# A change to a kernel

A Trainium2 kernel in raw Bass. Each change is traced through the code before it is run; then its result is given, and at the end why.

## The inputs

From the reference program:

~~~python
D_MODEL = 1024
BATCH = 1
SEQ = 512
DEPTH = 2
HEAD_DIM = 64
N_MEM = 256
MEM_HEADS = 4
CROSS_WIDTH = MEM_HEADS * HEAD_DIM
MIX_WIDTH = 12 * HEAD_DIM
ATTN_WIDTH = MIX_WIDTH + CROSS_WIDTH
EPS = 1e-6
NEG = -1e30
MLA_HEADS = 12
MLA_Q_RANK = 384
MLA_KV_RANK = 256
MLA_NOPE = 64
MLA_ROPE = 32
MLA_V = 64
MLA_QK = MLA_NOPE + MLA_ROPE
ROPE_THETA = 10000.0
Q_BLOCK = 128
MLA_IN = MLA_Q_RANK + MLA_KV_RANK + MLA_ROPE + CROSS_WIDTH
SWA_Q_HEADS = 12
SWA_KV_HEADS = 4
SWA_GROUP = SWA_Q_HEADS // SWA_KV_HEADS
WINDOW = 128
SWA_IN = (SWA_Q_HEADS + 2 * SWA_KV_HEADS) * HEAD_DIM + CROSS_WIDTH
D_FF = 4 * D_MODEL
N_MLA_LAYERS = (DEPTH + 1) // 2
N_SWA_LAYERS = DEPTH // 2
DEPTH_2 = 1
CONV_WIDTH_A = D_MODEL // 2
CONV_K = 3
N_HEADS = 8
N_KV_GROUPS = 2
HEADS_PER_GROUP = N_HEADS // N_KV_GROUPS
ATTN_WIDTH_2 = N_HEADS * HEAD_DIM
KV_WIDTH = N_KV_GROUPS * HEAD_DIM
CMP_BLOCK = 32
CMP_STRIDE = 16
SEL_BLOCK = 64
N_SEL = 16
WINDOW_2 = 512
N_NSA_BRANCH = 3
D_FF_2 = 2816
def setup_inputs(seed=0):
    out = dict(first_inputs(seed))
    for name, value in second_inputs(seed + 1).items():
        if name != "x":
            out[name + "_2"] = value
    return out
def setup_inputs(seed=0):
    import zlib
    import numpy as np
    out = dict(_drawn_inputs(seed))
    spreads = {}
    factors = {'attn_norm_g': 5.722,
     'mem_norm_g': 8.0,
     'mla_q_norm_g': 8.0,
     'mla_kv_norm_g': 8.0,
     'swa_sinks': 21.64,
     'norm1_g_2': 3.039,
     'q_norm_g_2': 31.841,
     'k_norm_g_2': 32.543,
     'cmp_k_pe_2': 23.021,
     'cmp_v_pe_2': 31.632,
     'norm2_g_2': 14.154,
     'ffn_conv_b_2': 20.921}
    for name, (base, spread) in spreads.items():
        noise = np.random.default_rng([zlib.crc32(name.encode()), seed]).standard_normal(out[name].shape)
        drawn = base * np.exp(spread * noise) if base else spread * noise
        out[name] = __import__('jax').numpy.asarray(drawn.astype(out[name].dtype))
    for name, factor in factors.items():
        out[name] = (out[name] * factor).astype(out[name].dtype)
    return out
~~~

## The kernel

This version passes the check below. Parts that the changes do not touch are left out, as marked.

~~~python
import itertools
import math
from contextlib import ExitStack
import numpy as np
import concourse.bass as bass
from concourse import mybir
F32 = mybir.dt.float32
F32R = mybir.dt.float32r
I32 = mybir.dt.int32
ALU = mybir.AluOpType
ACT = mybir.ActivationFunctionType
AXX = mybir.AxisListType.X
P = 128
S = 512
NT = S // P
D = 1024
KD = D // P
# ... lines 18 to 20 left out
HD = 64
NH = 12
MH = 4
ROPE = 32
QK = HD + ROPE
KQ, KKV = 3, 2
NROPE, FIRST_Q, MEM1 = NH * ROPE // P, 10, 8
NKV = 4
NH2 = 8
NG = 2
# ... lines 31 to 33 left out
NCH = 4
FF2 = 22
FF2P = 24
RING = 4
# ... lines 38 to 53 stand in the diff
GATE_AT += [41, 42, 43, 44, 46, 47, 48, 50] + [53 + k for k in range(8)]
MERGE_AT = (63, 64, 65, 66, 67, 69, 70, 71)
UPT = 8
TW = UPT * P
# ... lines 58 to 64 left out
def columns(sizes):
    at, out = 0, {}
# ... lines 67 to 74 left out
GAIN, NGAIN = columns([
# ... lines 76 to 78 left out
class Plan:
    def __init__(self):
        self.steps, self.tile0, self.out0 = {}, {}, {}
        self.tiles = self.outs = 0
    def stage(self, name, tiles, outs, steps):
        self.tile0[name], self.out0[name] = self.tiles, self.outs
        self.steps[name] = [(self.tiles + t, c, w, k, self.outs + o) for t, c, w, k, o in steps]
        self.tiles += tiles
        self.outs += outs
    def count_marks(self):
        every = [s for steps in self.steps.values() for s in steps]
        last_tile, last_out, first_out = {}, {}, {}
        for i, (t, _, _, _, o) in enumerate(every):
# ... lines 92 to 98 left out
        at = 0
        for name, steps in self.steps.items():
# ... lines 101 to 104 left out
def by_output(n_out, n_k, n_kp=None):
    n_kp = n_kp or n_k
    return [((m * n_kp + k) // UPT, (m * n_kp + k) % UPT * P, P, k, m) for m in range(n_out) for k in range(n_k)]
# ... lines 108 to 112 left out
def make_plan():
    p = Plan()
    p.stage("in0", 8, 8, by_output(8, KD))
    layer = by_output(2, KD) + shift(by_tokens(KD, 2 * P, 2, 4), 2, 2)
    values = [(0, k * S, S, k, b) for b in range(NT) for k in range(KKV)]
    p.stage("mem", 9, MEM1 + 4, layer + shift(values, 4, 4) + shift(layer, 5, MEM1))
    up = by_output(6, KKV)
    up += [(1, 4 * P + k * 256, 256, k, 6 + b) for b in range(NT) for k in range(KKV)]
    up += shift(by_output(NROPE + NH // 2, KQ), 2, FIRST_Q)
    p.stage("up0", 6, FIRST_Q + NROPE + NH // 2, up)
# ... lines 123 to 129 stand in the diff
    p.stage("mlp1", 64, 64, mlp)
    width = 2 * P + NGATE
    p.stage("in2", 23, 24, by_output(8, KD) + shift(by_output(12, KD), 8, CHANNELS)
            + [(20 + k // 3, k % 3 * width, width, k, LAST_V - NT + 1 + b) for b in range(NT) for k in range(KD)])
    p.stage("gates", 2 * EARLY_GATES, 2 * EARLY_GATES, by_output(2 * EARLY_GATES, KD))
    merge, tile, o = [], 0, 0
# ... lines 136 to 141 left out
    p.stage("merge", tile, o, merge)
# ... lines 143 to 148 left out
SPLIT_AT, NSPLIT = columns([("in0", 2), ("mem", 4), ("in1", 10), ("in2", 6)])
NORMS = [("in0", KD), ("mem", KD), ("c_kv", KKV), ("c_q", KQ), ("mlp0", KD), ("in1", KD), ("mlp1", KD),
         ("final", KD), ("norm1", KD), ("norm2", KD)]
NORM_NO = {name: i for i, (name, _) in enumerate(NORMS)}
# ... lines 153 to 165 left out
    step = fn(1) - fn(0)
    assert all(fn(j) == fn(0) + j * step for j in range(n - 1))
    return i * step + fn(0) if step else fn(0)
class Order:
    def __init__(self, eng, sem):
        self.eng, self.sem, self.n, self.more = eng, sem, 0, 0
    def step(self, ins):
        ins.then_inc(self.sem, 1)
        self.n += 1
    def wait(self):
        self.eng.wait_ge(self.sem, self.more + self.n)
    def then(self, ins):
        self.step(ins)
        self.wait()
class Unit:
    def __init__(self, passes, nk, mask, values, out_half, out_cols, start=True, stop=True, head_end=None,
                 first=0, sink=False, weight=1.0, head=0, pair_end=False, group_end=False):
        self.passes, self.nk, self.mask = passes, nk, mask
        self.values = values
        self.out_rows, self.out_cols = slice(HD * out_half, HD * out_half + HD), out_cols
        self.start, self.stop = start, stop
        self.head_end = head_end
        self.weight = weight
        self.nb = -(-nk // P)
        self.keys = slice(first, first + nk)
        self.head, self.pair_end, self.group_end = head, pair_end, group_end
        self.terms = slice(first, first + nk + sink)
def program(nc, stream, gains, consts, x, mem, pos_rows, pos_cols, cmp_w1, cmp_w2, out):
    plan = PLAN
    ctx = ExitStack()
    with ctx:
        def tensor(stack, name, shape, dt=F32):
            row = 4 * math.prod(shape[1:])
            return stack.enter_context(nc.sbuf_tensor(name, shape, dt, align_bytes=32 if row % 2048 else 2048))
        X = tensor(ctx, "X", [P, KD, S])
        XH = tensor(ctx, "XH", [P, KD, S], F32R)
        XL = tensor(ctx, "XL", [P, KD, S], F32R)
        RAW = tensor(ctx, "RAW", [P, RING, TW])
        WH = tensor(ctx, "WH", [P, RING, TW], F32R)
        WL = tensor(ctx, "WL", [P, RING, TW], F32R)
        ACC = tensor(ctx, "ACC", [P, S])
        SQ = tensor(ctx, "SQ", [P, S])
        TMP = tensor(ctx, "TMP", [P, 2, S])
        RBC = tensor(ctx, "RBC", [P, S])
# ... lines 210 to 225 left out
        BANK = [ctx.enter_context(nc.psum_tensor(f"bank{i}", [P, S], F32)) for i in range(8)]
        with ExitStack() as block1:
# ... lines 228 to 234 left out
            with ExitStack() as mla:
                V0 = tensor(mla, "V0", [P, NT, NH * HD])
                with ExitStack() as late:
                    QT0 = tensor(late, "QT0", [QK, NH, S])
                    KT0 = tensor(late, "KT0", [QK, NH, S])
                with ExitStack() as mixed:
                    MIX0 = tensor(mixed, "MIX0", [P, NH, S], F32R)
# ... lines 242 to 260 left out
            with ExitStack() as swa:
                Q1 = tensor(swa, "Q1", [P, NH, S], F32R)
# ... lines 263 to 269 left out
        with ExitStack() as block2:
# ... lines 271 to 275 left out
            with ExitStack() as before:
# ... lines 277 to 282 left out
                with ExitStack() as q_k_v:
# ... lines 284 to 298 left out
                    NRCOL = POSQ
# ... lines 300 to 313 left out
        def signal(name):
            if name not in signals:
                signals[name] = ctx.enter_context(nc.semaphore(name))
            return signals[name]
        raw_in = [signal(f"raw_in{j}") for j in range(RING)]
        hi_done, lo_done = signal("hi_done"), signal("lo_done")
        products_done = signal("products_done")
        drained = signal("drained")
# ... lines 322 to 334 left out
        IDENT, ONES, TRI = const("ident", 0, P), const("ones", 0, P), const("tri", 0, S)
        def blk(t, n=1):
            return slice(t * P, (t + n) * P)
        def stacked(q, k_hi, k_lo):
            return [(q, k_hi), (q, k_lo)]
        def pair_order(heads):
            return [(2 * pair + odd, b) for pair in range(heads // 2) for b in range(NT) for odd in range(2)]
        def cross_units(layer, tile):
            return [Unit(stacked(QX[:, h, blk(b)], KMH[:, layer, h, :], KML[:, layer, h, :]), NMEM, TRI[:, 0:NMEM],
                         [VM[:, layer, kb, HD * h:HD * h + HD] for kb in range(2)], h % 2, blk(b), head=NH + h,
                         pair_end=b == NT - 1 and h % 2, group_end=b % 2 and h % 2, head_end=tile(NH // 2 + h // 2))
                    for h, b in pair_order(MH)]
        def over_queries(own, k):
# ... lines 348 to 357 stand in the diff
                g = h // (NH // NKV)
                kb0 = max(b - 1, 0)
                nk = (b + 1 - kb0) * P
                first = 2 * P - nk
                last = b == NT - 1 and h % 2
                units.append(Unit(
                    stacked(Q1[:, h, blk(b)], K1H[:, g, kb0 * P:kb0 * P + nk], K1L[:, g, kb0 * P:kb0 * P + nk]),
# ... lines 365 to 392 left out
        def turned_part(part, j):
            first = 4 if j % NT >= 2 else 2 * (j // NT % 2)
            return part[:, first:first + j % NT + 1, blk(j % 2)]
        def turned_blocks(part, j, kb, bank):
            small = 2 * (j // NT % 2)
            if kb == 0:
                return part[:, small:5:4 - small, :], bank[:].rearrange("p (a n) -> p a n", a=2)
            if j % NT < 2:
# ... lines 401 to 414 stand in the diff
                else:
                    first = (7 - pair % 2, 0, 2, 4)[b]
                cells = [(odd, first + kb) for kb in range(u.nb)]
                u.turned = (PT1, TMP)[odd][:].rearrange("p a n -> p (a n)")[:, blk(first, u.nb)]
# ... lines 419 to 451 left out
        def _(sp):
            def load(n, slot, source):
                if not (isinstance(n, int) and n < RING):
                    sp.wait_ge(lo_done, n - RING + 1)
                sp.dma_start(RAW[:, slot, :], source).then_inc(raw_in[slot], 16)
# ... lines 457 to 468 left out
            sp.dma_start(MEM[:], mem).then_inc(mem_in, 16)
# ... lines 470 to 477 left out
            for m in range(KD):
                sp.wait_ge(drained, plan.out0["ffn_down"] + m + 1)
# ... lines 480 to 482 left out
        def _(pool):
            def lo_piece(n, slot, piece):
                if piece == 0:
                    pool.wait_ge(hi_done, n + 1)
                c = slice(piece * TW // 4, (piece + 1) * TW // 4)
                ins = pool.tensor_tensor(WL[:, slot, c], RAW[:, slot, c], WH[:, slot, c].bitcast(F32), ALU.subtract)
                if piece == 3:
                    ins.then_inc(lo_done, 1)
            def lo_part(n, slot):
                for piece in range(4):
                    lo_piece(n, slot, piece)
# ... lines 494 to 510 left out
            def converted(stage):
                return plan.out_tile[plan.out0[stage] - 1] + AHEAD + 1
            def normalise(name, i):
                units, prob = ATTENTION[name]
                row, c = prob[i % len(prob)][:, units[i].keys], i % 8
# ... lines 516 to 519 left out
            def memory_key_low(j):
                pool.wait_ge(signal("split_hi"), 3 + j)
                for half in range(2):
                    rows = slice(HD * half, HD * half + HD)
                    for to in range(2):
# ... lines 525 to 527 left out
                        if half + to < 2:
                            own.then(ins)
                ins.then_inc(signal("split_lo"), 1)
                pool.wait_ge(signal("split_lo"), 3 + j)
            late = converted("wo0") - AHEAD
            lo_parts(0, late)
# ... lines 534 to 544 stand in the diff
            for pair in range(NH // 2):
                if pair >= EARLY_Q - 1:
                    lo_part(early, early % RING)
                    early += 1
                for b in range(NT):
                    bias(pair, b)
            late = plan.out_tile[plan.out0["in1"] + 13] + AHEAD + 1
# ... lines 552 to 555 left out
            lo_parts(late, plan.out_tile[plan.out0["gates"]] + 1)
            tile = plan.out_tile[plan.out0["gates"]] + 1
# ... lines 558 to 564 left out
        def _(pe):
            def product(dst, lhs, rhs, start, stop):
                pe.matmul(dst, lhs[0], rhs[0], start=start, stop=False)
                pe.matmul(dst, lhs[0], rhs[1], start=False, stop=False)
                return pe.matmul(dst, lhs[1], rhs[0], start=False, stop=stop)
            def dense(steps_of, i, act, n_tok=S, token_major=(), ready=None, after=None, seen=None, o0=None,
                      in_late_bank=None):
                seen = set() if seen is None else seen
                tiles_seen = set()
                first = steps_of(0 if not isinstance(i, int) else i)
                o0 = first[0][4] if o0 is None else o0
                for j, (t, c, w, k, o, mark, start, stop) in enumerate(first):
                    if start and o >= RING:
                        pe.wait_ge(drained, over(lambda n: steps_of(n)[j][4] - RING + 1, i, dense.n))
                    if ready and (r := ready(o - o0, k, i)) is not None and r[2] not in seen:
                        seen.add(r[2])
                        pe.wait_ge(r[0], r[1])
                    if t not in tiles_seen:
                        tiles_seen.add(t)
                        pe.wait_ge(lo_done, over(lambda n: steps_of(n)[j][0] + 1, i, dense.n))
                    weights = WH[:, t % RING, c:c + w], WL[:, t % RING, c:c + w]
                    bank = BANK[LATE_BANK if o == in_late_bank else o % RING]
                    if o - o0 in token_major:
                        tok = token_major[o - o0]
                        ins = product(bank[:, 0:w], [a[:, blk(tok)] for a in act(o - o0, k)], weights, start, stop)
                    else:
                        ins = product(bank[0:w, 0:n_tok], weights, act(o - o0, k), start, stop)
                    if mark:
                        ins.then_inc(products_done, 1)
                    for step in (after or {}).get(o - o0 if stop else (o - o0, k), []):
                        step()
# ... lines 596 to 599 left out
                def step():
                    pe.wait_ge(added, squares_end(norm))
                    for t in range(tokens // P):
                        ins = pe.matmul(BANK[bank][:, t:t + 1], squares_sum(norm)[:, blk(t)], ONES[:, 0:1],
                                        start=True, stop=True)
                    ins.then_inc(sums_done, 1)
                return step
            def scales(norm, tokens=S, column=RCOL, bank=5):
                def step():
                    n = NORM_NO[norm]
                    if n:
                        pe.wait_ge(scale_used, n - (norm == "norm1"))
                    pe.wait_ge(column_done, n + 1)
                    for t in range(tokens // P):
                        ins = pe.transpose(BANK[bank][:, blk(t)], column[:, t:t + 1].to_broadcast([P, P]), IDENT)
                    ins.then_inc(scale_done, 1)
# ... lines 616 to 622 left out
            def attention(name, *ready, meanwhile={}):
                units, prob = ATTENTION[name]
                for sem, value in ready:
                    pe.wait_ge(sem, value)
                rotated = name == "mla"
                n, ns, nt = len(units), len(SCORES[name]), len(TURNED[name])
                for i in range(n + VALUE_LAG[name]):
                    for step in meanwhile.get(i, []):
                        step()
                    if i < n:
# ... lines 633 to 635 left out
                        elif name == "swa":
                            pe.wait_ge(signal("column_zeroed"), i + 1)
                        else:
# ... lines 639 to 646 stand in the diff
                            ins = pe.matmul(BANK[SCORES[name][i % ns]][:, u.keys], q, k, start=n_pass == 0,
                                            stop=n_pass == len(u.passes) - 1)
                        ins.then_inc(signal(name + "_scores"), 1)
                    j = i - VALUE_LAG[name]
                    if 0 <= j and name in PAIRED and j % NT == NT - 1:
# ... lines 652 to 654 left out
                        if u.head and not u.stop:
                            pe.wait_ge(signal(name + "_lo"), u.head)
                        if name == "nsa" and u.stop:
                            g, at = divmod(u.head, NH2 // NG)
# ... lines 659 to 668 left out
                    if 0 <= j < n:
# ... lines 670 to 674 left out
                        if j >= nt and name in PAIRED:
                            pe.wait_ge(signal(name + "_pt_lo"), j - nt + 1)
                        elif j >= nt:
                            wait_copied(name, j - nt)
                        elif name == "nsa" and j == 2:
                            pe.wait_ge(signal("cmp_copied"), 1)
                        if j == 0:
                            pe.wait_ge(drained, AFTER[name])
                            if name == "nsa":
# ... lines 684 to 690 stand in the diff
                        group, pair = [u for u in units if u.group == units[j].group], j // 8
                        for last in range(j + 1 - len(group), j + 1):
                            wait_copied(name, last)
                        if pair >= 2:
                            pe.wait_ge(signal(name + "_lo"), pair - 1)
                        for even, odd in zip(group[0::2], group[1::2]):
                            for kb, u in itertools.product(range(even.nb), (even, odd)):
                                ins = pe.matmul(BANK[HEAD_OUT[name][pair % 2]][u.out_rows, u.out_cols], u.values[kb],
# ... lines 699 to 705 stand in the diff
                def part(which):
                    return lambda c: all_steps[(2 * c + which) * per:(2 * c + which + 1) * per]
                def chunk(i, seen, after=None):
                    dense(part(0), i, operand(XH, XL), after=after, seen=seen,
                          ready=lambda o, k, _: (signal(name + "_x_lo"), k + 1, k))
                    dense(part(1), i, operand(HH, HL),
                          ready=lambda o, k, _: (signal(name + "_h_lo"),
# ... lines 713 to 722 left out
            def first_outputs(n, after):
                steps = [plan.steps["in0"][j * KD:(j + 1) * KD] for j in range(n)]
# ... lines 725 to 728 left out
                for outs, parts in arrival:
                    for part in parts:
                        a, ready, k = (XH, "in0_x_hi", int(part[1])) if part[0] == "h" else (XL, "in0_x_lo", int(part[1]))
                        for j in outs:
# ... lines 733 to 736 left out
                            if j == 0:
                                pe.wait_ge(signal(ready), k + 1)
                            t, c, width, _, o, _, _, _ = steps[j][k]
                            pe.matmul(BANK[o % RING][:], WH[:, t % RING, c:c + width], a[:, k, :], start=part == "h0", stop=False)
                for j in range(n):
                    pe.wait_ge(lo_done, j + 1)
# ... lines 743 to 745 left out
                    ins.then_inc(products_done, 1)
# ... lines 747 to 752 left out
            def rotate_key():
                pe.wait_ge(signal("late_consts_in"), 16)
                pe.wait_ge(drained, plan.out0["in0"] + 6)
                pe.matmul(BANK[6][HD:QK, :], const("rot_mla", HD, ROPE)[HD:QK, :], KR[HD:QK, :], start=True, stop=True
                          ).then_inc(signal("key_rotated"), 1)
            def mem_operand(o, k):
                return (XH[:, k, :], XL[:, k, :]) if 4 <= o < MEM1 else (MH_[:, k, :], ML_[:, k, :])
            dense(lambda _: plan.steps["mem"], 0, mem_operand, n_tok=NMEM,
# ... lines 761 to 772 stand in the diff
                  ready=lambda o, k, i: (signal("in1_x_lo"), k + 1, k),
                  after={(1, 2): [sums("in1")], 1: [scales("in1")]})
            def late_query(tile, k):
                def step():
                    t, c, w, _, o, mark, start, stop = in1[late0 + (tile - EARLY_Q) * KD + k]
                    if start:
                        pe.wait_ge(drained, o if tile > EARLY_Q else plan.out0["in1"] + 6)
                        pe.wait_ge(lo_done, t + 1)
                    ins = product(BANK[LATE_BANK][:], (WH[:, t % RING, c:c + w], WL[:, t % RING, c:c + w]),
                                  (XH[:, k, :], XL[:, k, :]), start, stop)
                    if mark:
# ... lines 784 to 808 stand in the diff
                pe.wait_ge(signal("head_squares"), j + 1)
                squares = (ACC, SQ)[j % 2]
                for b in range(NT):
                    at = b * NH + 2 * j
                    ins = pe.matmul(BANK[6 - j // 3][:, at:at + 2], squares[:, blk(b)], const("head_rows", 0, 2), start=True,
# ... lines 814 to 822 left out
            def compress(step):
                if step == 1:
                    pe.wait_ge(signal("w_cmp_in"), 32)
                    pe.wait_ge(drained, plan.out0["in2"] + CHANNELS)
# ... lines 827 to 847 left out
            def cmp_scores(_):
                pe.wait_ge(signal("kc_done"), 1)
                pe.wait_ge(signal("head_done"), 6)
                for half in range(2):
                    for b in (2 * half, 2 * half + 1):
                        for pair in range(NH2 // 2):
                            at = b % 2 * 256 + pair * 64
# ... lines 855 to 868 left out
            dense(lambda _: plan.steps["in2"], 0, operand(XH, XL),
                  token_major={LAST_V - 3 + b: b for b in range(NT)},
                  ready=lambda o, k, i: (signal("in2_x_lo"), k + 1, k), after=after)
            def early_product(t, c, w, k, o, mark, start, stop):
                def step():
                    if start:
                        pe.wait_ge(drained, o if o > plan.out0["gates"] else o - NT)
                        pe.wait_ge(lo_done, t + 1)
                    ins = product(BANK[LATE_BANK][:], (WH[:, t % RING, c:c + w], WL[:, t % RING, c:c + w]),
                                  (XH[:, k, :], XL[:, k, :]), start, stop)
                    if mark:
                        ins.then_inc(products_done, 1)
                return step
            late = {4: [cmp_turn]}
# ... lines 883 to 890 left out
            dense(lambda _: plan.steps["merge"][KD:], 0, merge_operand, o0=plan.out0["merge"],
                  ready=lambda o, k, i: (signal("nsa_lo"), 2 * k + 2, k) if merged[o][1] == "b" else None)
            dense(lambda _: plan.steps["wo2"], 0, operand(MIXH, MIXL),
                  ready=lambda o, k, i: (signal("mix_lo"), MERGE_ORDER.index(k) + 1, k))
# ... lines 895 to 903 left out
            dense(lambda _: plan.steps["ffn_down"], 0, operand(H2H, H2L),
                  ready=lambda o, k, i: (signal("h2_lo"), k + 1, k))
        @block.scalar
        def _(act):
            act.wait_ge(signal("acc_set"), 1)
            act.activation(UNUSED[:], ACC[:, 0:1], ACT.Copy).then_inc(signal("acc_read"), 1)
            ahead = [0]
            def hi_part(tile_of, i, n_iter=NCH):
                slot = tile_of(i if isinstance(i, int) else 1) % RING
# ... lines 913 to 916 left out
            def keep_ahead(o, tiles=AHEAD):
                while ahead[0] <= min(plan.out_tile[o] + tiles, plan.tiles - 1):
                    n = ahead[0]
                    hi_part(lambda c: n, 0)
                    ahead[0] += 1
# ... lines 922 to 997 left out
            def mlp(name, norm_after, gain_after, stage_after):
                o0, t0 = plan.out0[name], plan.tile0[name]
# ... lines 1000 to 1039 left out
            for m in range(KD):
# ... lines 1041 to 1043 left out
                if m == 0:
                    act.wait_ge(signal("half_tile_in"), 16)
                    act.activation(WH[:, 0, 0:TW // 2], RAW[:, 0, 0:TW // 2], ACT.Copy).then_inc(signal("half_tile_hi"), 1)
                elif m == 1:
                    act.wait_ge(raw_in[0], 16)
                    act.activation(WH[:, 0, TW // 2:], RAW[:, 0, TW // 2:], ACT.Copy).then_inc(hi_done, 1)
# ... lines 1050 to 1061 left out
            for m in range(KD):
                act.activation(MH_[:, m, :], MEM[:, m, :], ACT.Copy, scale=gain("mem", m)).then_inc(signal("mem_hi"), 1)
            def c_out(j):
                act.wait_ge(products_done, plan.out_mark[in0 + j])
# ... lines 1066 to 1089 left out
            act.wait_ge(products_done, plan.out_mark[in0 + 7])
            for j in range(KKV + KQ):
                norm_gain = gain("c_kv", j) if j < KKV else gain("c_q", j - KKV)
                act.activation(XH[:, j, :], C32[:, j, :], ACT.Copy, scale=norm_gain).then_inc(signal("c_hi"), 1)
# ... lines 1094 to 1096 left out
            def value_out(o, b, first, n):
                act.wait_ge(products_done, plan.out_mark[o])
# ... lines 1099 to 1118 left out
            up0 = plan.out0["up0"]
            keep_ahead(up0)
            act.wait_ge(products_done, plan.out_mark[memo + MEM1 + 3])
# ... lines 1122 to 1124 left out
            for b in range(NT):
                keep_ahead(up0 + 6 + b)
                value_out(up0 + 6 + b, b, S, NH * HD - S)
            act.wait_ge(signal("key_placed"), 16)
            for r in range(NROPE):
                keep_ahead(up0 + FIRST_Q + r)
                act.wait_ge(signal("q0_roped"), r + 1)
# ... lines 1132 to 1139 stand in the diff
                    split_k((drained, memo + MEM1 + j + 1), KMV[:, j, :], KMH[:, 1, 2 * j:2 * j + 2, :])
            output_projection("wo0", "mlp0", "mlp0", meanwhile=split_keys_of_layer_1)
            mlp("mlp0", "in1", "attn1", "in1")
            in1 = plan.out0["in1"]
            keep_ahead(in1)
            std("in1")
            for o in range(6 + EARLY_Q):
                keep_ahead(in1 + o)
                if 1 <= o < 3:
                    split_k((drained, in1 + o), PROB1[:, o - 1, :], K1H[:, 2 * (o - 1):2 * o, :])
                elif o >= 7:
                    split_q((drained, in1 + o), PROB1[:, o - 5, :], Q1[:, 2 * (o - 7):2 * (o - 6), :])
            split_q((drained, in1 + 6 + EARLY_Q), PROB1[:, 1 + EARLY_Q, :], Q1[:, 2 * EARLY_Q - 2:2 * EARLY_Q, :])
# ... lines 1153 to 1160 stand in the diff
            output_projection("wo1", "mlp1", "mlp1")
            act.wait_ge(signal("gains_done"), 1)
            act.dma_start(POSB2[:], pos_rows[1]).then_inc(signal("pos2_in"), 16)
            mlp("mlp1", "final", "final_norm1", "in2")
            in2 = plan.out0["in2"]
            keep_ahead(in2)
            std("final")
            std("norm1")
            def head_square(j):
# ... lines 1170 to 1174 left out
                act.activation((ACC, SQ)[j % 2][:], R32[:, j, :], ACT.Square).then_inc(signal("head_squares"), 1)
# ... lines 1176 to 1214 left out
            def cmp_exp(_):
                for half in range(2):
                    act.wait_ge(signal("cmp_shifted"), half + 1)
                    act.activation(PC[:, half, :], PC[:, half, :], ACT.Exp, scale=-1.0).then_inc(signal("cmp_exp"), 1)
# ... lines 1219 to 1226 left out
            for b in range(NT):
                o = in2 + LAST_V - NT + 1 + b
                keep_ahead(o, 1)
                act.wait_ge(products_done, plan.out_mark[o])
                act.activation(VN[:, b, :, :, 0:HD], BANK[o % RING][:, 0:2 * P].rearrange("p (r g n) -> p r g n", r=2, g=NG),
                               ACT.Copy, scale=RCOL[:, b:b + 1]).then_inc(signal("v_hi"), 1)
                act.wait_ge(drained, o + 1)
                act.activation(GATE[:, b, :], BANK[o % RING][:, 2 * P:2 * P + NGATE], ACT.Exp,
                               scale=NRCOL[:, b:b + 1]).then_inc(signal("gate_exp"), 1)
# ... lines 1236 to 1241 left out
            late = {5: cmp_copy}
# ... lines 1243 to 1245 left out
            for at, m in enumerate(MERGE_ORDER):
# ... lines 1247 to 1256 left out
                act.wait_ge(signal("mix_done"), at + 1)
# ... lines 1258 to 1281 left out
        def _(dve):
# ... lines 1283 to 1292 left out
            def scale_columns(norm, width, tokens=S, factor=1.0, of_normed=False, bank=4, dst=RCOL, base=RCOL):
                n, nt = NORM_NO[norm], tokens // P
                dve.wait_ge(sums_done, n + 1)
                if of_normed:
# ... lines 1297 to 1299 left out
                    dve.tensor_scalar(VAR[:, 0:nt], VAR[:, 0:nt], EPS, None, ALU.add).then_inc(signal("var_done"), 1)
# ... lines 1301 to 1308 left out
                else:
                    dve.reciprocal(dst[:, 0:nt], STD[:, 0:nt]).then_inc(column_done, 1)
# ... lines 1311 to 1315 left out
            def x_lo(stage, norm_gain, m):
                dve.wait_ge(signal(stage + "_x_hi"), m + 1)
                dve.scalar_tensor_tensor(XL[:, m, :], X[:, m, :], gain(norm_gain, m), XH[:, m, :].bitcast(F32),
# ... lines 1319 to 1325 stand in the diff
                    rows = slice(HD * half, HD * half + HD)
                    if by is None:
                        ins = dve.tensor_copy(dst[:, 2 * j + half, :], bank[rows, 0:dst.shape[-1]])
                    else:
                        ins = dve.scalar_tensor_tensor(dst[:, 2 * j + half, :], bank[rows, :], factor, by[rows, :],
                                                       ALU.mult, ALU.mult)
                    if not half:
                        own.step(ins)
                ins.then_inc(drained, 1)
            def split_value(o, n, dst, by=None, factor=1.0):
                bank = output(o)
                if n >= 4:
                    dve.wait_ge(signal("split_lo"), n - 3)
# ... lines 1339 to 1343 left out
            def split_lo_q(n, src, dst):
                dve.wait_ge(signal("split_hi"), n + 1)
                own.step(dve.tensor_tensor(dst[HD:P, 0, :], src[0:HD, :], dst[0:HD, 0, :].bitcast(F32), ALU.subtract))
                dve.tensor_tensor(dst[0:HD, 1, :], src[HD:P, :], dst[HD:P, 1, :].bitcast(F32), ALU.subtract
                                  ).then_inc(signal("split_lo"), 1)
            def split_lo_k(n, src, hi, lo):
# ... lines 1350 to 1357 left out
                ins.then_inc(signal("split_lo"), 1)
# ... lines 1359 to 1371 left out
            def attention(name, meanwhile={}):
                units, prob = ATTENTION[name]
                n = len(units)
                for i in range(n + VALUE_LAG[name] + 2):
# ... lines 1376 to 1385 left out
                    if i < n:
                        u = units[i]
                        row = prob[i % len(prob)]
# ... lines 1389 to 1396 left out
                    if 2 <= i < n + 2 and not normed_by_pool(name, i - 2):
                        u, c = units[i - 2], (i - 2) % 8
                        row = prob[(i - 2) % len(prob)][:, u.keys]
# ... lines 1400 to 1418 left out
                    if 0 <= j < n and (units[j].head_end if name in PAIRED else units[j].pair_end):
# ... lines 1420 to 1424 left out
                        if name in PAIRED:
                            own.then(dve.tensor_tensor(HEAD_LOW[0:HD, :], bank[0:HD, :], hi.bitcast(F32), ALU.subtract))
                            dve.tensor_tensor(lo, bank[HD:P, :], HEAD_LOW[0:HD, :], ALU.add).then_inc(signal(name + "_lo"), 1)
                        else:
                            dve.tensor_tensor(lo, bank[:], hi.bitcast(F32), ALU.subtract).then_inc(signal(name + "_lo"), 1)
            def output_projection(stage, norm, x_stage):
                o0 = plan.out0[stage]
# ... lines 1432 to 1466 left out
            def mlp(name, norm_after, gain_after, stage_after):
                o0 = plan.out0[name]
# ... lines 1469 to 1517 left out
            dve.memset(ACC[:], 1.0).then_inc(signal("acc_set"), 1)
# ... lines 1519 to 1530 left out
                dve.scalar_tensor_tensor(ML_[:, m, :], MEM[:, m, :], gain("mem", m), MH_[:, m, :].bitcast(F32),
                                         ALU.mult, ALU.subtract).then_inc(signal("mem_lo"), 1)
# ... lines 1533 to 1546 left out
            dve.tensor_tensor(KR[HD:QK, :], output(in0 + 5)[HD:QK, :], RBC[HD:QK, :], ALU.mult).then_inc(drained, 1)
# ... lines 1548 to 1587 left out
            up0 = plan.out0["up0"]
# ... lines 1589 to 1591 left out
            def query_rope(r):
                bank, turned = output(up0 + FIRST_Q + r), BANK[6 + r % 2]
                if r >= 2:
                    dve.wait_ge(signal("q0_placed"), r - 1)
# ... lines 1596 to 1599 left out
                dve.wait_ge(drained, up0 + FIRST_Q + r + 1)
                dve.tensor_tensor(TMP[:, r % 2, :], TMP[:, r % 2, :], turned[:], ALU.add).then_inc(signal("q0_roped"), 1)
            dve.wait_ge(signal("late_consts_in"), 16)
            own.then(dve.tensor_tensor(COS0[:], COS0[:], ACC[:], ALU.mult))
            own.then(dve.scalar_tensor_tensor(SIN0[:], SIN0[:], const("rot_sign"), ACC[:], ALU.mult, ALU.mult))
            dve.wait_ge(signal("key_placed"), 16)
# ... lines 1606 to 1615 stand in the diff
            mlp("mlp0", "in1", "attn1", "in1")
            in1 = plan.out0["in1"]
            scale_columns("in1", D)
            scale_rows("in1", RBC)
            s1 = SPLIT_AT["in1"]
# ... lines 1621 to 1629 left out
            for m in range(EARLY_Q + 1):
                if m < EARLY_Q:
                    split_value(in1 + 6 + m, s1 + 2 + m, PROB1[:, 2 + m, :], RBC, -SCALE)
                if m < 3:
                    dve.wait_ge(drained, in1 + 5 + m)
                    dve.memset(BANK[SCORES["swa"][m]][:, 2 * P:2 * P + 1], 0.0).then_inc(signal("column_zeroed"), 1)
                if m:
                    split_lo_q(s1 + 1 + m, PROB1[:, 1 + m, :], Q1[:, 2 * m - 2:2 * m, :])
            def late_query(tile):
                def step():
                    dve.wait_ge(products_done, plan.out_mark[in1 + 6 + tile])
                    if tile >= EARLY_Q + 2:
                        dve.wait_ge(signal("split_lo"), s1 + 1 + tile)
                    dve.scalar_tensor_tensor(QX1[tile % 2], BANK[LATE_BANK][:], -SCALE, RBC[:], ALU.mult, ALU.mult
                                             ).then_inc(drained, 1)
                return step
# ... lines 1646 to 1653 stand in the diff
                              ALU.mult).then_inc(signal("gains_done"), 1)
            dve.wait_ge(signal("gains_done"), 1)
            mlp("mlp1", "final", "final_norm1", "in2")
            scale_columns("final", D, dst=RMEM)
# ... lines 1658 to 1667 left out
            def in2_out(o):
# ... lines 1669 to 1693 left out
                elif o < 6:
                    dve.tensor_tensor(R32[:, o, :], bank[:], RBC[:], ALU.mult).then_inc(drained, 1)
                else:
# ... lines 1697 to 1699 left out
                    dve.tensor_tensor(PROB2[:, (0, 1, 1)[q], :], bank[:], RBC[:], ALU.mult).then_inc(drained, 1)
# ... lines 1701 to 1824 left out
                def step():
                    dve.wait_ge(products_done, plan.out_mark[plan.out0["gates"] + j])
                    dve.tensor_tensor(GATES[:, j, :], BANK[LATE_BANK][:], RBC[:], ALU.mult).then_inc(drained, 1)
# ... lines 1828 to 1906 left out
    n, _, width = blocks.shape
# ... lines 1908 to 1910 left out
        at = b % per_tile * width
# ... lines 1912 to 2034 left out
~~~

## The check

Each version is built for the chip and then run in the instruction-level simulator with its race detector on. The run must end, and the outputs must be finite and agree with the reference within bounds. A version can fail by a data race, a semaphore race, a deadlock, NaN or inf, wrong values, a read of memory that it has not written, or a refusal by the build. The simulator fills memory that was never written with NaN and refuses most reads of bytes that still belong to an earlier tile.

## Change 1, to the kernel above

~~~diff
--- before.py
+++ after.py
@@ -38,16 +38,21 @@
 AHEAD = 3
 TURN_LAG, VALUE_LAG = 5, {"mla": 7, "swa": 7, "nsa": 8}
 PAIRED = ("nsa",)
+def is_cross(name, i):
+    return i < MH * NT if name == "mla" else name == "swa" and i >= NH * NT
 def normed_by_pool(name, i):
     b = i % 8 // 2
-    return name == "nsa" or i >= 48 or (True if name == "mla" else False)
+    return name == "nsa" or is_cross(name, i) or name == "mla" and b >= 2
 def copied_by_vector(name, i):
     b = i % 8 // 2
-    return b % 2 == 1 if i >= 48 else b >= 2 if name == "mla" else False
+    return b % 2 == 1 if is_cross(name, i) else name == "mla" and b == 3
 def count_before(of, name, i):
     return sum(of(name, j) for j in range(i))
 CHANNELS, LAST_V = 8, 23
-EARLY_Q, LATE_BANK, EARLY_K = 2, 7, 6
+EARLY_Q, LATE_BANK, EARLY_K = 2, 7, {"mla": 7, "swa": 6}
+EARLY_OUT = {"mla": (16, 16, 17, 18, 19, 20, 21), "swa": (3, 7, 11, 16, 17, 18)}
+EARLY_NOPE, NOPE_AT = 2, (1, 5, 9, 13)
+OUT_ORDER = {"mla": (6, 7, 0, 1, 2, 3, 4, 5), "swa": tuple(range(KD))}
 NGATE = 3 * NH2
 MERGE_ORDER, EARLY_GATES = (7, 0, 1, 2, 3, 4, 5, 6), 3
 GATE_AT = [max(k - 3, 0) for k in range(8)] + [10 * j + 1 + k for j in range(1, 4) for k in range(8)]
@@ -123,7 +128,8 @@
     mlp = []
     for c in range(NCH):
         mlp += shift(by_output(CH, KD), 16 * c, 16 * c) + shift(by_output(KD, CH), 16 * c + 8, 16 * c + 8)
-    p.stage("wo0", 8, 8, by_output(8, KD))
+    wo0 = by_output(8, KD)
+    p.stage("wo0", 8, 8, [wo0[m * KD + k] for m in range(8) for k in OUT_ORDER["mla"]])
     p.stage("mlp0", 64, 64, mlp)
     p.stage("in1", 12, 14, by_output(2, KD) + shift(by_tokens(KD, 2 * P, NT, 4), 2, 2) + shift(by_output(8, KD), 4, 6))
     p.stage("wo1", 8, 8, by_output(8, KD))
@@ -348,10 +354,11 @@
             at = own[:, 2 * k:2 * k + 2, :] if k < NH // 2 else QX[:, 2 * k - NH:2 * k - NH + 2, :]
             return at[:, 0, :], at[:, 1, :]
         def mla_units():
-            return [Unit([(QT0[:, h, blk(b)], KT0[:, h, 0:(b + 1) * P])], (b + 1) * P, TRI[:, S - (b + 1) * P:S],
+            return cross_units(0, lambda k: over_queries(MIX0, k)) + [
+                    Unit([(QT0[:, h, blk(b)], KT0[:, h, 0:(b + 1) * P])], (b + 1) * P, TRI[:, S - (b + 1) * P:S],
                          [V0[:, kb, HD * h:HD * h + HD] for kb in range(b + 1)], h % 2, blk(b), head=h,
                          pair_end=b == NT - 1 and h % 2, group_end=b % 2 and h % 2, head_end=over_queries(MIX0, h // 2))
-                    for h, b in pair_order(NH)] + cross_units(0, lambda k: over_queries(MIX0, k))
+                    for h, b in pair_order(NH)]
         def swa_units():
             units = []
             for h, b in pair_order(NH):
@@ -401,14 +408,14 @@
                 return part[:, small + 1, blk(1)], bank[:, blk(1)]
             first = max(kb, 2)
             return part[:, 4 + kb, blk(first - 2, NT - first)], bank[:, blk(first, NT - first)]
-        AFTER = {"mla": plan.out0["wo0"], "swa": plan.out0["in1"] + 6 + EARLY_Q, "nsa": plan.out0["gates"]}
+        AFTER = {"mla": plan.out0["up0"] + FIRST_Q + NROPE + EARLY_NOPE, "swa": plan.out0["in1"] + 6 + EARLY_Q, "nsa": plan.out0["gates"]}
         SCORES = {name: [(o + q) % RING for q in range(3)] for name, o in AFTER.items()}
-        TURNED = {name: [(o + 3) % RING, 4] + {"mla": [7], "swa": [], "nsa": [6]}[name] for name, o in AFTER.items()}
+        TURNED = {name: [(o + 3) % RING, 4] + {"mla": [], "swa": [], "nsa": [6]}[name] for name, o in AFTER.items()}
         def place_turned(name):
             used, group = {}, 0
             for i, u in enumerate(ATTENTION[name][0]):
                 b, odd, pair = i % 8 // 2, i % 2, i // 8
-                if i >= NH * NT:
+                if is_cross(name, i):
                     first = 2 * b
                 elif name == "mla":
                     first = (7, 0, 4, 0)[b]
@@ -534,11 +541,14 @@
             pool.wait_ge(lo_done, late)
             memory_key_low(0)
             memory_key_low(1)
-            for n in range(late, converted("wo0")):
-                lo_part(n, n % RING)
+            lo_part(late, late % RING)
+            pieces = [(late + 1 + n // 4, n % 4) for n in range(8)]
             for i in range((NH + MH) * NT):
                 if normed_by_pool("mla", i):
                     normalise("mla", i)
+                    if not is_cross("mla", i) and pieces:
+                        n, piece = pieces.pop(0)
+                        lo_piece(n, n % RING, piece)
             early = plan.out_tile[plan.out0["in1"] + 5 + EARLY_Q] + AHEAD + 1
             lo_parts(converted("wo0"), early)
             pool.wait_ge(signal("dist_done"), 1)
@@ -639,8 +649,11 @@
                             pe.wait_ge(drained, AFTER[name] - 3 + i)
                             if name == "nsa":
                                 pe.wait_ge(signal("gate_exp"), i + 1)
-                        if rotated and i < NH * NT and i % (4 * NT) == 0:
-                            pe.wait_ge(signal("q0_placed"), u.head // 4 + 1)
+                        if rotated and not is_cross(name, i):
+                            if i % (4 * NT) == 0:
+                                pe.wait_ge(signal("q0_placed"), u.head // 4 + 1)
+                            if i % (2 * NT) == 0 and u.head // 2 >= EARLY_NOPE:
+                                pe.wait_ge(drained, plan.out0["up0"] + FIRST_Q + NROPE + u.head // 2 + 1)
                         if name == "swa" and i % (2 * NT) == 0:
                             pe.wait_ge(signal("split_lo"), SPLIT_AT["in1"] + 3 + i // (2 * NT))
                         for n_pass, (q, k) in enumerate(u.passes):
@@ -684,7 +697,7 @@
                                 pe.wait_ge(signal("gate_exp"), NT)
                         row = prob[j % len(prob)][:, u.keys]
                         for kb in range(u.nb):
-                            ins = pe.transpose(BANK[TURNED[name][j % nt]][:, blk(kb)], row[:, blk(kb)], IDENT)
+                            ins = pe.transpose(BANK[TURNED[name][j % len(TURNED[name])]][:, blk(kb)], row[:, blk(kb)], IDENT)
                         ins.then_inc(signal(name + "_turned"), 1)
                     j = i - VALUE_LAG[name]
                     if 0 <= j and name not in PAIRED and units[j].group_end:
@@ -699,7 +712,7 @@
                                                 u.turned[:, blk(kb)], start=kb == 0, stop=kb == u.nb - 1)
                         ins.then_inc(signal(name + "_values"), 1)
             def heads_ready(name):
-                return lambda o, k, i: (signal(name + "_lo"), k + 1, k)
+                return lambda o, k, i: (signal(name + "_lo"), OUT_ORDER[name].index(k) + 1, k)
             def mlp(name):
                 all_steps = plan.steps[name]
                 per = len(all_steps) // NCH // 2
@@ -761,12 +774,42 @@
                   token_major={2: 0, 3: 1, MEM1 + 2: 0, MEM1 + 3: 1} | {4 + b: b for b in range(NT)},
                   ready=lambda o, k, i: (signal("c_lo"), k + 1, ("c", k)) if 4 <= o < MEM1 else (signal("mem_lo"), k + 1, k),
                   after={0: [scales("c_kv", column=RKV)], 1: [rotate_key], 4: [sums("c_q")], MEM1: [scales("c_q", column=RQ)]})
-            dense(lambda _: plan.steps["up0"], 0,
+            up0, late0 = plan.steps["up0"], len(plan.steps["up0"]) - (NH // 2 - EARLY_NOPE) * KQ
+            dense(lambda _: up0[:late0], 0,
                   lambda o, k: (XH[:, k if o < FIRST_Q else KKV + k, :], XL[:, k if o < FIRST_Q else KKV + k, :]),
                   token_major={6 + b: b for b in range(NT)},
                   ready=lambda o, k, i: (signal("c_lo"), (k if o < FIRST_Q else KKV + k) + 1, (k, o < FIRST_Q)))
-            attention("mla", (signal("split_lo"), SPLIT_AT["mem"] + 2))
-            dense(lambda _: plan.steps["wo0"], 0, lambda o, k: over_queries(MIX0, k), ready=heads_ready("mla"))
+            def late_nope(j):
+                def step():
+                    t, c, w, k, o, mark, start, stop = up0[late0 + j]
+                    if start:
+                        pe.wait_ge(drained, o)
+                    pe.wait_ge(lo_done, t + 1)
+                    ins = product(BANK[LATE_BANK][:], (WH[:, t % RING, c:c + w], WL[:, t % RING, c:c + w]),
+                                  (XH[:, KKV + k, :], XL[:, KKV + k, :]), start, stop)
+                    if mark:
+                        ins.then_inc(products_done, 1)
+                return step
+            def early_output(name, steps, own, n):
+                def step():
+                    t, c, w, k, o, _, start, _ = steps[n]
+                    if start:
+                        pe.wait_ge(drained, o)
+                        pe.wait_ge(lo_done, t + 1)
+                    pe.wait_ge(signal(name + "_lo"), n + 1)
+                    product(BANK[LATE_BANK][:], (WH[:, t % RING, c:c + w], WL[:, t % RING, c:c + w]),
+                            over_queries(own, k), start, False)
+                return step
+            def late_first(name, steps):
+                n = EARLY_K[name]
+                return steps[KD:KD + n] + steps[n:KD] + steps[KD + n:]
+            wo0 = plan.steps["wo0"]
+            late = {NOPE_AT[j // KQ] + j % KQ: [late_nope(j)] for j in range((NH // 2 - EARLY_NOPE) * KQ)}
+            for n, at in enumerate(EARLY_OUT["mla"]):
+                late.setdefault(NH * NT + at, []).append(early_output("mla", wo0, MIX0, n))
+            attention("mla", (signal("split_lo"), SPLIT_AT["mem"] + 2), meanwhile=late)
+            dense(lambda _: late_first("mla", wo0), 0, lambda o, k: over_queries(MIX0, k), ready=heads_ready("mla"),
+                  o0=plan.out0["wo0"], in_late_bank=plan.out0["wo0"])
             mlp("mlp0")
             in1, late0 = plan.steps["in1"], 2 * KD + NT * KD + EARLY_Q * KD
             dense(lambda _: in1[:late0], 0, operand(XH, XL), token_major={2 + b: b for b in range(NT)},
@@ -784,25 +827,13 @@
                         ins.then_inc(products_done, 1)
                 return step
             wo1 = plan.steps["wo1"]
-            def early_output(k):
-                def step():
-                    t, c, w, _, o, _, start, _ = wo1[k]
-                    if start:
-                        pe.wait_ge(drained, o)
-                        pe.wait_ge(lo_done, t + 1)
-                    pe.wait_ge(signal("swa_lo"), k + 1)
-                    product(BANK[LATE_BANK][:], (WH[:, t % RING, c:c + w], WL[:, t % RING, c:c + w]),
-                            over_queries(Q1, k), start, False)
-                return step
             late = {}
             for tile in range(EARLY_Q, 8):
                 for k in range(KD):
-                    slot = max(k - 3, 0) if tile == EARLY_Q else 8 * tile - 15 + min(k, KD - 2)
-                    late.setdefault(slot, []).append(late_query(tile, k))
-            for k in range(EARLY_K):
-                late[NH * NT + (1, 2, 4, 6, 8, 11)[k]] = [early_output(k)]
+                    late.setdefault(max(8 * tile - 17 + k, 0), []).append(late_query(tile, k))
+            late |= {NH * NT + at: [early_output("swa", wo1, Q1, n)] for n, at in enumerate(EARLY_OUT["swa"])}
             attention("swa", meanwhile=late)
-            dense(lambda _: wo1[KD:KD + EARLY_K] + wo1[EARLY_K:KD] + wo1[KD + EARLY_K:], 0, lambda o, k: over_queries(Q1, k), ready=heads_ready("swa"),
+            dense(lambda _: late_first("swa", wo1), 0, lambda o, k: over_queries(Q1, k), ready=heads_ready("swa"),
                   o0=plan.out0["wo1"], in_late_bank=plan.out0["wo1"])
             mlp("mlp1")
             def head_sum(j):
@@ -1132,8 +1163,9 @@
                 for i in range(4):
                     ins = act.activation(QT0[HD:QK, 4 * r + i, :], TMP[ROPE * i:ROPE * (i + 1), r % 2, :], ACT.Copy)
                 ins.then_inc(signal("q0_placed"), 1)
-            keep_ahead(up0 + FIRST_Q + NROPE + NH // 2 - 1)
-            attention("mla")
+            nope = up0 + FIRST_Q + NROPE
+            keep_ahead(nope + EARLY_NOPE - 1)
+            attention("mla", {at + KQ: lambda o=nope + EARLY_NOPE + j: keep_ahead(o) for j, at in enumerate(NOPE_AT)})
             act.dma_start(POSB1[:], pos_rows[0]).then_inc(signal("pos1_in"), 16)
             def split_keys_of_layer_1():
                 for j in range(2):
@@ -1153,8 +1185,8 @@
             def late_query(tile):
                 dst = Q1[:, 2 * tile:2 * tile + 2, :] if tile < 6 else QX[:, 2 * tile - NH:2 * tile - NH + 2, :]
                 return lambda: split_q((drained, in1 + 7 + tile), QX1[tile % 2], dst)
-            late = {8 * tile - 7 - 2 * (tile == EARLY_Q): late_query(tile) for tile in range(EARLY_Q, 8)}
-            late |= {8 * tile - 14: lambda o=in1 + 6 + tile: keep_ahead(o) for tile in range(EARLY_Q, 8)}
+            late = {8 * tile - 8: late_query(tile) for tile in range(EARLY_Q, 8)}
+            late |= {max(8 * tile - 18, 0): lambda o=in1 + 6 + tile: keep_ahead(o) for tile in range(EARLY_Q, 8)}
             attention("swa", late)
             act.dma_start(W1[:], cmp_w1).then_inc(signal("w_cmp_in"), 16)
             act.dma_start(W2[:], cmp_w2).then_inc(signal("w_cmp_in"), 16)
@@ -1319,7 +1351,8 @@
                                          ALU.mult, ALU.subtract).then_inc(signal(stage + "_x_lo"), 1)
             def output(o):
                 dve.wait_ge(products_done, plan.out_mark[o])
-                return BANK[LATE_BANK if o in (plan.out0["wo1"], plan.out0["merge"]) else o % RING]
+                late = o in (plan.out0["wo0"], plan.out0["wo1"], plan.out0["merge"]) or AFTER["mla"] <= o < plan.out0["wo0"]
+                return BANK[LATE_BANK if late else o % RING]
             def both_halves(o, dst, j, by=None, factor=1.0):
                 bank = output(o)
                 for half in range(2):
@@ -1606,10 +1639,13 @@
             dve.wait_ge(drained, up0 + FIRST_Q)
             for r in range(NROPE):
                 query_rope(r)
-            for m in range(NH // 2):
-                both_halves(up0 + FIRST_Q + NROPE + m, QT0[0:HD, :, :], m, ACC)
+            def query_nope(m, scale=RBC):
+                both_halves(up0 + FIRST_Q + NROPE + m, QT0[0:HD, :, :], m, scale)
+            for m in range(EARLY_NOPE):
+                query_nope(m, ACC)
+            own.then(dve.tensor_copy(RBC[:], ACC[:]))
             dve.wait_ge(signal("late_consts_in"), 16)
-            attention("mla")
+            attention("mla", {at + KQ: lambda m=EARLY_NOPE + j: query_nope(m) for j, at in enumerate(NOPE_AT)})
             for j in range(2):
                 split_lo_k(4 + j, KMV[:, j, :], KMH[:, 1, 2 * j:2 * j + 2, :], KML[:, 1, 2 * j:2 * j + 2, :])
             output_projection("wo0", "mlp0", "mlp0")
@@ -1646,8 +1682,8 @@
             def late_query_lo(tile):
                 dst = Q1[:, 2 * tile:2 * tile + 2, :] if tile < 6 else QX[:, 2 * tile - NH:2 * tile - NH + 2, :]
                 return lambda: split_lo_q(s1 + 2 + tile, QX1[tile % 2], dst)
-            late = {8 * tile - 8 - 2 * (tile == EARLY_Q): late_query(tile) for tile in range(EARLY_Q, 8)}
-            late |= {8 * tile - 5 - 2 * (tile == EARLY_Q): late_query_lo(tile) for tile in range(EARLY_Q, 8)}
+            late = {8 * tile - 9: late_query(tile) for tile in range(EARLY_Q, 8)}
+            late |= {8 * tile - 6: late_query_lo(tile) for tile in range(EARLY_Q, 8)}
             attention("swa", late)
             output_projection("wo1", "mlp1", "mlp1")
             dve.tensor_tensor(GF[:], GV[:, GAIN["final"]:GAIN["final"] + KD], GV[:, GAIN["norm1"]:GAIN["norm1"] + KD],
~~~

### Trace

1. The hunks in order.
 - Helpers: `is_cross`, `normed_by_pool`, `copied_by_vector`, `EARLY_K`, `EARLY_OUT`, `NOPE_AT`, `OUT_ORDER`.
 - Plan: the k order inside each wo0 output.
 - `mla_units`: cross units move to 0..15, causal units to 16..63.
 - `AFTER["mla"]` and `TURNED["mla"]`: bank 7 is released.
 - `place_turned`: test by `is_cross`.
 - Pool: the lo parts of two tiles are cut into pieces inside attention.
 - PE: query waits, `late_nope`, `early_output`, `late_first`, and the swa slots.
 - ACT: `keep_ahead` and `split_q` iterations.
 - DVE: `output()` bank choice, `query_nope`, the RBC copy, and the swa iterations.

2. Numbers. Outputs start at: in0 0, mem 8, up0 20, wo0 39, mlp0 47, in1 111, wo1 125. `AFTER["mla"]` = 20+10+3+2 = 35, so the score banks are 3, 0, 1 and the turned banks 2, 4. Ring outputs 31, 32, 33 used banks 3, 0, 1, and PE waits `drained` 32, 33, 34 for i = 0, 1, 2. The first transpose waits 35, which covers output 34 in bank 2. The bank handover is ordered.

3. Late nope outputs 35..38 go to bank 7. The DVE picks bank 7 through `AFTER["mla"] <= o < plan.out0["wo0"]`, so the two sides agree. Did anything use bank 7 before? `query_rope(1)` did, through `BANK[6 + r % 2]`; its DVE read precedes the nope drains in DVE order, and `pe.wait_ge(drained, o)` with o = 35 comes after it. Later starts wait 36, 37, 38, one drain each.

4. Could that wait cycle? PE runs output 35 at i = 1, 2, 3, and the DVE drains it at iteration 4. PE starts output 36 at i = 5. Even if the DVE step stands at the end of its iteration, it needs scores 4, issued at PE iteration 4. The last output has PE 13..15 and DVE 16. No cycle.

5. Weight tiles. up0 holds tiles 17..22, and its query steps start in tile 19. Late steps 15..26 lie in tile 20 (one), 21 (eight) and 22 (three). `late0` cuts off 4*3 = 12 steps, exactly 15..26. Pool has finished tiles 0..22 at `wait_ge(lo_done, late)` with late = 23. ACT: `keep_ahead(34)` reaches tile 23, 35 reaches 24 (needs tile 20 finished, PE i = 1), and 38 reaches 25 at iteration 16 (needs tile 21, PE i = 11). Each need is met by an earlier PE iteration.

6. Pool converts tile 23, then 24 and 25 as eight pieces. `not is_cross` and `b >= 2` first hold at unit 20; tile 25 piece 0 follows unit 28. ACT has issued those hi parts by iterations 4 and 16. The four pieces keep order, and piece 3 increments `lo_done`. Sixteen or more slots of this kind exist, so all eight are used and `lo_parts(26, early)` continues correctly.

7. Are queries ready? Causal unit 16 is head 0: q0_placed 1; unit 32 waits 2, unit 48 waits 3. Pairs 2..5 wait `drained` at i = 32, 40, 48, 56 for 36..39, the counts of outputs 35..38. Pairs 0 and 1 are outputs 33, 34, covered by the `drained` 35 wait at PE iteration 5. Cross keys of layer 0: `memory_key_low(0)` and `(1)` bring `split_lo` to 4, which equals SPLIT_AT["mem"] + 2.

8. Is memory under MIX0 safe? MIX0 opens where `late` closed, so it lies over QT0 pair by pair. Cross results go to QX, not MIX0. The first MIX0 write follows unit 23, while `query_nope` ends at iteration 16. Head pair k overwrites only finished queries.

9. The RBC copy: `own.then` waits for it before the next read. ACC itself is the earlier scale, so the value is the same. Whether attention scratch touches RBC is in left-out lines; swa's late queries read RBC inside its attention. c_q in XH/XL must also survive to PE i = 15; no printed write lands there in between.

10. Turned buffers. Cross b = 3 uses blocks 6..7, and causal unit 16 (b = 0) uses block 7. Unit 16's copy must follow the values of units 12..15, PE iteration 22. The first PE wait on copy 16 is transpose 18 at iteration 23, with nt now 2. 22 is before 23, so no deadlock. Within a causal pair b = 3 (0..3) overlaps b = 1 (0..1): unit 6 of the pair transposes at offset 11, after values at offset 10. The reuse bookkeeping lines are left out.

11. wo0. `OUT_ORDER` puts cross pairs 6, 7 first, the order in which heads now finish. `early_output` n takes `steps[n]`, k = 6, 7, 0..4, and waits `mla_lo` n+1, which matches. The last runs at i = 69 and needs the pair of units 48..55, whose values run at 62. The loop reaches 70, so all seven run. Its start waits `drained` 39, clearing nope output 38 from bank 7.

12. `late_first` with n = 7 gives steps 8..14, then 7, then 15 on. Step 7 (k = 5) closes output 39 in bank 7 through `in_late_bank`, and DVE `output(39)` reads bank 7. Steps 8..14 are neither last in tile 24 nor last of output 40, so the marks keep plan order. `heads_ready` gives k = 5 the value 8. Output 40 starts in bank 0 with data already consumed by attention before its last transposes.

13. swa slots. Tile 2 has PE 0..6, DVE 7, ACT 8, lo 10, use at 16. Tile 7 has PE 39..46, DVE 47, lo 50, use at 56. No dict keys collide: DVE 7,15.. against 10,18..; ACT 8,16.. against 0,6,14... Early outputs run at 51, 55, 59, 64, 65, 66; the start waits `drained` 125, given by DVE iteration 47.

14. Tight spot: PE starts tile 3 at i = 7 and waits `drained` 120, which the DVE gives inside its own iteration 7; likewise 15, 23. Is that a cycle? PE runs `meanwhile` before scores i. If the DVE ran its step after waiting for scores 7, both would stop. Before `if i < n:` the DVE loop has ten left-out lines, where such a call can stand; the call is not printed in either place. Standing first, it needs only PE iteration 6. This remains open.

15. ACT `keep_ahead` at 8*tile-18 needs the previous tile's last product, issued at PE iteration 8*tile-18 before its scores; that PE step needs nothing from ACT's same iteration. Pool's `lo_part` at bias pair p needs ACT iteration max(8p-10, 0), ahead of unit 8p.

16. Weighing. No printed line gives a race or a wrong count. The riskiest new access is reuse of bank 7 by nope and wo0; `pe.wait_ge(drained, o)` and the enlarged `output()` test close it. The remaining danger is the same-iteration handshake of step 14, a deadlock if the DVE call stands late. The forecast is a pass.

Verdict before the run: it passes the check (chance of passing: 83 in 100).

### Result

The version passed the check. It also gave the right result on a Trainium2 chip.

## Why change 1 passed

A near version failed with a data race:

~~~text
RaceCondition: Single-core race (core 0)
WRITE(ACC) without proper synchronization with prior op READ(ACC) which is DVE instruction #139, but this WRITE is only synchronized with DVE instructions through #134.
Prior Instruction I-12436 : DVE TensorScalarPtr wait:S[products_done]>=40 out=[dt.float32@QT0_set+2048:[[6144, 64], [1, 512]]] in=[dt.float32@bank7_set:[[512, 64], [1, 512]], 1, dt.float32@ACC_set:[[512, 64], [1, 512]]] op0=AluOpType.mult reverse0=False op1=AluOpType.mult reverse1=False apply_transpose=False is_tensor_scalar_addr=False is_scalar_tensor_tensor=True is_tensor_tensor_scan=False negate_second_output=False  update:S[dve_own]++1
[cut]
~~~

From that version to this one:

~~~diff
--- before.py
+++ after.py
@@ -1640,8 +1640,9 @@
             for r in range(NROPE):
                 query_rope(r)
-            def query_nope(m):
-                both_halves(up0 + FIRST_Q + NROPE + m, QT0[0:HD, :, :], m, ACC)
+            def query_nope(m, scale=RBC):
+                both_halves(up0 + FIRST_Q + NROPE + m, QT0[0:HD, :, :], m, scale)
             for m in range(EARLY_NOPE):
-                query_nope(m)
+                query_nope(m, ACC)
+            own.then(dve.tensor_copy(RBC[:], ACC[:]))
             dve.wait_ge(signal("late_consts_in"), 16)
             attention("mla", {at + KQ: lambda m=EARLY_NOPE + j: query_nope(m) for j, at in enumerate(NOPE_AT)})
~~~

In this version the scale of the late query tiles has to outlive the start of attention. Outputs 35 to 38 are now scaled inside `attention("mla", ...)`, at iterations 4, 8, 12 and 16. `query_nope(m, scale=RBC)` reads RBC there, and `own.then(dve.tensor_copy(RBC[:], ACC[:]))` fills it first and waits for the copy. Only the two early tiles still read ACC.

The near version read ACC in all six. Its message names one of the late reads. The instruction takes `bank7_set` and `ACC_set`, and writes `QT0_set+2048`. 2048 = 4 × 512 elements is head 4, the first half of m = 2, which is output 35. A WRITE(ACC) was ordered only behind DVE instruction #134, and this read is #139. The message as printed does not show which instruction writes ACC, and the printed attention lines do not either. Likely it is scratch or row work begun once the old last ACC reader was done. Before the change all six tiles were scaled ahead of `attention("mla")`, so no read came that late.

The deciding rule, from the message, is that a write must be ordered after every earlier read. That nothing in attention overwrites RBC rests on left-out lines and the passing run.

Bank 7 holds too: PE's `pe.wait_ge(drained, o)` and the DVE's `output()` agree on it.

The trace in hindsight. The forecast was right. Steps 3, 4 and 11 decide the bank 7 handover, and their counts hold: start 35, `drained` waits 35 to 38, then 39. Step 9 came nearest to the near version's fault. It named the RBC copy and left open whether attention scratch touches RBC, but never asked why ACC could not be read that late, and step 16 ranked bank 7 first. Step 12's closing sentence on bank 0 is a claim without a quoted line. Steps 9, 10 and 14 rest in part on left-out lines. The pass settles step 14's doubt, since PE's `drained` 120 at iteration 7 did not deadlock, and shows no race on RBC or the turned buffers.

To carry over. When a computation moves from before a phase into it, check for every operand it reads, scale buffers included, that the phase's writers are ordered after the new last read. If not, look for a waited copy into a buffer that the phase leaves alone.
